# A change to a kernel

A Trainium2 kernel in Tile. Each change is traced through the code before it is run; then its result is given, and at the end why.

## The inputs

From the reference program:

~~~python
D_MODEL = 1024
BATCH = 1
SEQ = 256
DEPTH = 2
N_A_LAYERS = DEPTH // 2
N_B_LAYERS = DEPTH - N_A_LAYERS
EPS = 1e-6
NEG_INF = -1e30
ROPE_THETA = 10000.0
GLA_HEADS = 4
GLA_DK = D_MODEL // (2 * GLA_HEADS)
GLA_DV = D_MODEL // GLA_HEADS
GLA_GATE_RANK = 16
GLA_TAU = 16.0
GLA_CHUNK = 64
GLA_IN = 2 * GLA_HEADS * GLA_DK + 2 * GLA_HEADS * GLA_DV + GLA_GATE_RANK
NSA_HEADS = 16
NSA_KV_HEADS = 4
NSA_GROUP = NSA_HEADS // NSA_KV_HEADS
NSA_HEAD_DIM = D_MODEL // NSA_HEADS
CMP_BLOCK = 32
CMP_STRIDE = 16
CMP_HIDDEN = 4 * NSA_HEAD_DIM
SEL_BLOCK = 64
SEL_TOPK = 16
WINDOW = 512
NSA_QCHUNK = 32
NSA_IN = NSA_HEADS * NSA_HEAD_DIM + 3 * NSA_HEADS
NSA_KV_OUT = 6 * NSA_KV_HEADS * NSA_HEAD_DIM
FORCE_SCORE = 1e4
FFN_DIM = 2816
CONV_WIDTH = 3
gather_blocks = jax.vmap(jax.vmap(lambda blocks, ix: blocks[ix]))
DEPTH_2 = 1
CHUNK = 64
N_META = 16
D_MIX = D_MODEL
M_HEADS = 4
M_HEAD_DIM = (D_MIX // 2) // M_HEADS
M_WIDTH = M_HEADS * M_HEAD_DIM
CONV_W = 4
F_HEADS = 8
def setup_inputs(seed=0):
    out = dict(first_inputs(seed))
    for name, value in second_inputs(seed + 1).items():
        if name != "x":
            out[name + "_2"] = value
    return out
def setup_inputs(seed=0):
    import zlib
    import numpy as np
    out = dict(_drawn_inputs(seed))
    spreads = {}
    factors = {'gla_norm': 3.693,
     'kv_norm': 8.0,
     'cmp_pe_k': 8.0,
     'cmp_pe_v': 6.925,
     'norm_mix_2': 4.118,
     'b_igate_2': 64.0,
     'm_out_norm_2': 21.805,
     'f_q_norm_2': 8.0,
     'f_k_norm_2': 8.0,
     'norm_ffn_2': 22.996}
    for name, (base, spread) in spreads.items():
        noise = np.random.default_rng([zlib.crc32(name.encode()), seed]).standard_normal(out[name].shape)
        drawn = base * np.exp(spread * noise) if base else spread * noise
        out[name] = __import__('jax').numpy.asarray(drawn.astype(out[name].dtype))
    for name, factor in factors.items():
        out[name] = (out[name] * factor).astype(out[name].dtype)
    return out
~~~

## The kernel

This version passes the check below. Parts that the changes do not touch are left out, as marked.

~~~python
from contextlib import ExitStack
import concourse.bass as bass
import concourse.tile as tile
from concourse import mybir
F32 = mybir.dt.float32
F32R = mybir.dt.float32r
BF = mybir.dt.bfloat16
I32 = mybir.dt.int32
U32 = mybir.dt.uint32
AF = mybir.ActivationFunctionType
ALU = mybir.AluOpType
AX = mybir.AxisListType.X
PSUM = bass.MemoryType.PSUM
D = 1024
KT = 8
T = 256
# ... lines 17 to 19 left out
NF = FF // 128
# ... lines 21 to 37 left out
def prep(inp):
# ... lines 39 to 49 left out
    A = {}
    p = np.arange(128)[:, None]
    c = np.arange(128)[None, :]
    P0 = Pack()
# ... lines 54 to 142 left out
class Net:
    RAW, SPL = 4, 4
    TT = ((0, 128), (128, 128))
    TM = ((0, NMETA), (NMETA, 128), (NMETA + 128, 128))
    def __init__(self, tc, A, at, stack):
        self.tc, self.nc, self.A, self.at = tc, tc.nc, A, at
        self.es = stack
        self.k = 0
        self.bg = []
# ... lines 152 to 156 left out
        self.pp = stack.enter_context(tc.tile_pool(name="ps", bufs=8, space=PSUM))
        self.ident = self.t(self.cp, [128, 128])
        self.neg = self.t(self.cp, [128, 8])
        self.nc.gpsimd.memset(self.ident, 0.0)
        self.nc.gpsimd.affine_select(self.ident, self.ident, pattern=[[-1, 128]], compare_op=ALU.not_equal, fill=1.0, base=0,
                                     channel_multiplier=1)
        self.nc.gpsimd.memset(self.neg, -0.5)
    def pool(self, name, stack=None, side=None):
        return (stack or self.es).enter_context(self.tc.tile_pool(name=name, bufs=1, side=side, reuse_waits="tile"))
    def t(self, pool, shape, dt=F32, tag=None, bufs=None):
        self.k += 1
        kw = {}
        if tag:
            kw["tag"] = tag
        if bufs:
            kw["bufs"] = bufs
        return pool.tile(shape, dt, name=f"{tag or 'v'}_{self.k}", **kw)
    def ps(self):
        self.k += 1
        return self.pp.tile([128, 512], F32, name=f"ps_{self.k}", tag="ps")
    def consts(self, name, pool):
        n = self.A[name].shape[1]
        t = self.t(pool, [128, n])
        self.nc.scalar.dma_start(t, self.A[name])
        self.ctiles[name] = t
    def cc(self, what, src="c0"):
        a, b = self.at[src][what]
        return self.ctiles[src][:, a:b]
    def tick(self, n=1):
        for _ in range(n):
            while self.bg:
                try:
                    next(self.bg[0])
                    break
                except StopIteration:
                    self.bg.pop(0)
# ... lines 193 to 195 left out
    def unit(self, ap):
        nc = self.nc
        raw = self.t(self.wp, [128, 1024], F32, tag="raw", bufs=self.RAW)
        nc.sync.dma_start(raw, ap)
        hi = self.t(self.wp, [128, 1024], F32R, tag="whi", bufs=self.SPL)
        nc.scalar.activation(hi, raw, AF.Copy)
        lo = self.t(self.wp, [128, 1024], F32R, tag="wlo", bufs=self.SPL)
        nc.vector.tensor_sub(lo, raw, hi.bitcast(F32))
        return hi, lo
    def split(self, hi, lo, src):
        self.nc.scalar.activation(hi, src, AF.Copy)
        self.nc.vector.tensor_sub(lo, src, hi.bitcast(F32))
    def mm3(self, o, lh, ll, rh, rl, first, last):
        nc = self.nc
        nc.tensor.matmul(o, lh, rh, start=first, stop=False)
        nc.tensor.matmul(o, lh, rl, start=False, stop=False)
        nc.tensor.matmul(o, ll, rh, start=False, stop=last)
    def unit_w(self, ap, xh, xl, n, o):
        hi, lo = self.unit(ap)
        for k in range(KT):
            s = slice(k * 128, (k + 1) * 128)
            self.mm3(o, hi[:, s], lo[:, s], xh[:, k, :n], xl[:, k, :n], k == 0, k == KT - 1)
    def gemm_w(self, units, xh, xl, n, evac, per=1, ticks=1):
# ... lines 219 to 226 left out
    def gemm_t(self, units, xh, xl, tt, evac):
        for g in range(units.shape[0] // 4):
            ps = [self.ps() for _ in tt]
            for u in range(4):
                hi, lo = self.unit(units[4 * g + u])
# ... lines 232 to 241 left out
        self.nc.gpsimd.tensor_scalar(r, v, scale, EPS, op0=ALU.mult, op1=ALU.add)
# ... lines 243 to 249 left out
        nc.vector.tensor_scalar(v, v, scale, EPS, op0=ALU.mult, op1=ALU.add)
# ... lines 251 to 260 left out
        self.rp = self.pool(f"right{self.k}", self.right, "right")
# ... lines 262 to 268 left out
    def xt(self, pool=None, n=T, tag="xt"):
        return [self.t(pool or self.ap, [128, KT, n], F32R, tag=tag + c, bufs=1) for c in "hl"]
    def turn_half(self, xn, hi, lo, k, at):
# ... lines 272 to 274 left out
        src = p.rearrange("p (k t) -> p k t", k=4)
        self.split(hi[:, k:k + 4, at:at + 128], lo[:, k:k + 4, at:at + 128], src)
    class Norm:
# ... lines 278 to 297 left out
        def scale(self, t, i):
# ... lines 299 to 307 left out
        def turn(self, t, g, i=0):
            _, hi, lo = self.dests[i]
# ... lines 310 to 346 left out
    class Residual:
        def __init__(self, net, units, xh, xl):
            self.n, self.units, self.xh, self.xl = net, units, xh, xl
            self.ps = None
            self.done = 0
        def prod(self, ps, t, u, un):
            hi, lo = un
            for j in range(2):
                k, s = 2 * u + j, slice(512 * j, 512 * j + 512)
                a = slice(t * 128, t * 128 + 128)
                self.n.mm3(ps[t], self.xh[:, k, a], self.xl[:, k, a], hi[:, s], lo[:, s], k == 0, k == KT - 1)
        def step(self):
            if not self.ps:
                self.ps = [self.n.ps() for _ in range(2)]
            un = self.n.unit(self.units[self.done])
            for t in range(2):
                self.prod(self.ps, t, self.done, un)
            self.done += 1
        def finish(self, nrm, fill=None):
            n = self.n
            while self.done < 4:
                self.step()
                n.tick()
            for t in range(2):
                n.add_half(nrm, t, 0, self.ps[t])
            ps = [n.ps() for _ in range(2)]
            un = []
            for u in range(4):
                un.append(n.unit(self.units[4 + u]))
                self.prod(ps, 0, u, un[u])
            n.add_half(nrm, 0, 1, ps[0])
            nrm.start(0)
            self.prod(ps, 1, 0, un[0])
            self.prod(ps, 1, 1, un[1])
            nrm.turn(0, 0)
            self.prod(ps, 1, 2, un[2])
            nrm.turn(0, 1)
            self.prod(ps, 1, 3, un[3])
            n.add_half(nrm, 1, 1, ps[1])
            nrm.start(1)
            nrm.turn(1, 0)
            nrm.turn(1, 1)
    def lead(self, units, xh, xl, tt):
        un = [self.unit(units[u]) for u in range(4)]
        ps = [self.ps() for _ in tt]
        def prod(i):
            a = slice(tt[i][0], tt[i][0] + 128)
            for u in range(4):
                for j in range(2):
                    k, s = 2 * u + j, slice(512 * j, 512 * j + 512)
                    self.mm3(ps[i], xh[:, k, a], xl[:, k, a], un[u][0][:, s], un[u][1][:, s], k == 0, k == KT - 1)
        for i in range(len(tt) - 1):
            prod(i)
        def rest():
            prod(len(tt) - 1)
            return ps
        return rest
# ... lines 404 to 411 left out
        self.xh, self.xl = self.xt(n=L2)
# ... lines 413 to 419 left out
    def gla(self):
        nc = self.nc
        with ExitStack() as es:
# ... lines 423 to 428 left out
            xh, xl = self.xh, self.xl
# ... lines 430 to 445 left out
            def decays():
                z = self.t(sp, [128, 4, T])
                mn = self.t(sp, [128, 4, T])
                for h2 in range(2):
                    pz = self.ps()
                    for j in range(2):
# ... lines 452 to 454 left out
                        nc.scalar.activation(z[:, h], zs, AF.Abs, bias=ba[:, h:h + 1])
                        nc.vector.tensor_scalar(mn[:, h], zs, ba[:, h:h + 1], 0.0, op0=ALU.add, op1=ALU.min)
                nc.scalar.activation(z, z, AF.Exp, scale=-1.0)
                nc.scalar.activation(z, z, AF.Ln, bias=1.0)
                nc.vector.tensor_sub(z, mn, z)
                for h in range(4):
                    nc.vector.tensor_tensor_scan(b[:, h], ones, z[:, h], 0.0, op0=ALU.mult, op1=ALU.add)
# ... lines 462 to 465 left out
            def decay(m):
                n = 512 // m
                e = E[m] = self.t(sp, [128, 1024])
                ev, bv = view(e, m), view(bf, m)
                r = bv[:, :, 0, m - 1:m].to_broadcast([128, n, m])
                nc.vector.tensor_sub(ev[:, :, 0], r, bv[:, :, 0])
                nc.vector.tensor_sub(ev[:, :, 1], bv[:, :, 1], r)
                nc.scalar.activation(e, e, AF.Exp, scale=1.0 / 16.0)
            def evac_a(i, p):
                if i == 0:
                    nc.vector.tensor_copy(aT, p[:16, :T])
                    self.bg.append(decays())
                    return
                w, h = divmod(i - 1, 4)
                if w == 0:
                    nc.scalar.activation(qk[:, 0, h], p[:, :T], AF.Copy)
                else:
                    nc.scalar.activation(qk[:, 1, h], p[:, :T], AF.Copy, scale=128.0 ** -0.5)
            self.gemm_w(self.A["gla_a"], xh, xl, T, evac_a)
# ... lines 485 to 490 left out
            oh, ol = self.xt(sp)
            ss = self.t(sp, [128, 8])
            def products(m):
# ... lines 494 to 514 left out
                else:
                    mask = self.cc(f"m{m}", "cg") if m else self.ident
                    for t in range(2):
                        p = self.ps()
                        for h in range(4):
                            s = slice(t * 128, t * 128 + 128)
                            nc.tensor.matmul(p[:, h * 128:(h + 1) * 128], kk[:, h, s], qq[:, h, s], start=True, stop=True)
                        nc.vector.copy_predicated(att[:, t * 4:t * 4 + 4], mask[:, None, :].bitcast(U32).to_broadcast([128, 4, 128]),
                                                  p.rearrange("p (h t) -> p h t", h=4))
            def attention():
# ... lines 525 to 538 left out
                po = {}
                for t in range(2):
                    for h2 in range(2):
                        p = po[t, h2] = self.ps()
                        for j in range(2):
# ... lines 544 to 549 left out
                            nc.scalar.activation(sq, o, AF.Square, accum_out=ss[:, t * 4 + h:t * 4 + h + 1])
                    yield
                r = self.root(sp, ss, 8, 1.0 / 256)
                for t in range(2):
                    for h in range(4):
                        s = slice(h * 256, (h + 1) * 256)
                        nc.vector.scalar_tensor_tensor(on[:, t, s], po[t, h // 2][:, (h % 2) * 256:(h % 2 + 1) * 256], r[:, t * 4 + h:t * 4 + h + 1],
                                                       gg[:, s], op0=ALU.mult, op1=ALU.mult)
                    yield
                for t in range(2):
                    nc.vector.tensor_mul(on[:, t, :512], on[:, t, :512], rg[:, t, :512])
                    self.turn_half(on[:, t, :512], oh, ol, 0, t * 128)
                    yield
            def evac_b(g, ps):
                for t in range(2):
                    s = slice((g % 2) * 512, (g % 2) * 512 + 512)
# ... lines 566 to 569 left out
            self.bg.append(attention())
            self.gemm_t(self.A["gla_b"], xh, xl, self.TT, evac_b)
            self.drain()
            for t in range(2):
                nc.vector.tensor_mul(on[:, t, 512:], on[:, t, 512:], rg[:, t, 512:])
                self.turn_half(on[:, t, 512:], oh, ol, 4, t * 128)
            nrm = self.Norm(self, self.x, [("ffn0", self.xh, self.xl)])
            self.Residual(self, self.A["gla_o"], oh, ol).finish(nrm)
    def ffn(self, l, after, lead):
        nc = self.nc
        with ExitStack() as es:
            sp = self.pool(f"ffn{l}", es)
# ... lines 582 to 584 left out
            def evac(i, p):
                if i == 0:
                    self.close_right()
                    nrm.append(after())
                u = self.t(sp, [128, 2, T], tag="u", bufs=3)
                for j in range(2):
                    w = cw[:, i, j]
                    o, s = u[:, j], p[:, j * T:(j + 1) * T]
                    nc.scalar.activation(o, s, AF.Identity, bias=w[:, 3:4], scale=w[:, 2:3])
                    nc.vector.scalar_tensor_tensor(o[:, 1:], s[:, :T - 1], w[:, 1:2], o[:, 1:], op0=ALU.mult, op1=ALU.add)
                    nc.vector.scalar_tensor_tensor(o[:, 2:], s[:, :T - 2], w[:, 0:1], o[:, 2:], op0=ALU.mult, op1=ALU.add)
# ... lines 596 to 598 left out
                self.split(gh[:, i], gl[:, i], sg)
            nrm = []
            self.gemm_w(self.A[f"up{l}"], self.xh, self.xl, T, evac, per=2)
            nrm = nrm[0]()
            ps = [[self.ps() for _ in range(2)] for _ in range(2)]
            def prod(f, t, g):
                hi, lo = un[f]
                s, w = slice(t * 128, t * 128 + 128), slice(512 * g, 512 * g + 512)
                self.mm3(ps[t][g], gh[:, f, s], gl[:, f, s], hi[:, w], lo[:, w], f == 0, f == NF - 1)
            un = {}
# ... lines 609 to 614 stand in the diff
                self.tick()
            last = range(NF - LAST, NF)
            for f in last:
                un[f] = self.unit(self.A[f"dn{l}"][f])
                prod(f, 0, 0)
            self.add_half(nrm, 0, 0, ps[0][0])
            for f in last:
# ... lines 622 to 624 left out
            for f in last:
# ... lines 626 to 628 left out
            prod(last[0], 1, 1)
            prod(last[1], 1, 1)
            nrm.turn(0, 1)
            prod(last[2], 1, 1)
            prod(last[3], 1, 1)
            self.add_half(nrm, 1, 1, ps[1][1])
            nrm.start(1)
            self.rest = lead()
# ... lines 637 to 659 stand in the diff
            nc.gpsimd.tensor_copy(bid, self.ident)
            xh, xl, kh, kl = self.xh, self.xl, self.kh, self.kl
            kc = self.t(sp, [128, 2, 2, 16])
            vc = self.t(sp, [16, 256])
            vblk = self.t(sp, [128, 8, 2, 64])
            nc.gpsimd.memset(kc, 0.0)
            nc.gpsimd.memset(vc, 0.0)
            kT = self.t(sp, [128, 2, 2, T])
            qT = self.t(sp, [128, 8, T])
            qr = self.t(sp, [128, 8, T])
# ... lines 670 to 676 stand in the diff
                u = self.t(sp, [128, 2, T], tag="rp", bufs=1)
                nc.vector.tensor_mul(u, p.rearrange("p (j t) -> p j t", j=2), cn("sin")[:, None, :].to_broadcast([128, 2, T]))
                nc.gpsimd.tensor_mul(dst, raw, cn("cos")[:, None, :].to_broadcast([128, 2, T]))
                nc.vector.tensor_add(dst, dst, u)
            def rope_later(*a):
                yield
                rope(*a)
                yield
            xs = {}
            def spread(n, raw):
                yield
                xx = xs[n] = [self.t(sp, [128, 520]) for i in range(2)]
                nc.gpsimd.memset(xx[1][:, 512:], 0.0)
                for e in range(2):
                    p = self.ps()
                    nc.tensor.matmul(p, cn(f"dup{e}"), raw.rearrange("p j t -> p (j t)"), start=True, stop=True)
                    src = p.rearrange("p (j b s u) -> p j b s u", j=2, b=16, u=2)
                    for par in range(2):
                        r = slice(64 * par, 64 * par + 64)
                        for i in range(2):
                            nc.vector.tensor_add(xx[i][:, :512].rearrange("p (j e b s) -> p j e b s", j=2, e=2, s=8)[r, :, e],
                                                 src[r, :, :, :, par],
                                                 cn(f"pe{n}")[r, 8 * i:8 * i + 8][:, None, None, :].to_broadcast([64, 2, 16, 8]))
                yield
            def compress(n):
# ... lines 702 to 723 stand in the diff
                    for u in range(2):
                        nc.tensor.matmul(p[:, :64], cn("w2k")[:, u * 128:(u + 1) * 128], gT[:, u], start=u == 0, stop=u == 1)
                    for par in range(2):
                        r = slice(64 * par, 64 * par + 64)
                        nc.vector.tensor_copy(kc[r, :, par, :15], p[r, :64].rearrange("p (j u n) -> p j u n", j=2, u=2)[:, :, par, :15])
                    yield
                    return
                for h in range(4):
                    for u in range(2):
                        nc.tensor.matmul(p[:15, h * 64:(h + 1) * 64], gT[:, u, h * 16:h * 16 + 15], cn("w2v")[:, u * 64:(u + 1) * 64],
                                         start=u == 0, stop=u == 1)
                nc.vector.tensor_copy(vc[:15], p[:15, :256])
                yield
                p = self.ps()
                nc.tensor.matmul(p[:, :256], cn("rep")[:16], vc, start=True, stop=True)
                for j in range(2):
                    nc.vector.tensor_mul(vblk[:, 4 * j:4 * j + 4],
                                         p[:, j * 128:(j + 1) * 128].rearrange("p (u d) -> p u d", u=2)[:, None].to_broadcast([128, 4, 2, 64]),
                                         cn("blk").rearrange("p (g u) -> p g u", u=2)[:, :, :, None].to_broadcast([128, 4, 2, 64]))
                yield
            later = []
            def evac_kv(i, p):
                raw = self.t(sp, [128, 2, T], tag="kraw", bufs=2)
                nc.scalar.activation(raw.rearrange("p j t -> p (j t)"), p, AF.Copy)
                self.bg.insert(0, spread("kv"[i], raw) if i < 2 else rope_later(kT[:, i - 2], raw))
                if i < 2:
                    self.bg.append(compress("kv"[i]))
            ps = self.rest()
            for t in range(2):
                nc.scalar.activation(vs[:, t], ps[t], AF.Copy)
            sec = self.nrm.second()
            self.bg.append(sec)
# ... lines 756 to 772 stand in the diff
                for i in range(2):
                    for g in range(2):
                        f = 2 * i + g
                        nc.tensor.matmul(pc[i][32 * f:32 * f + 32, :T], kc[:, j].rearrange("p u n -> p (u n)"), qT[:, 4 * j + f],
                                         start=True, stop=True, tile_position=(0, 32 * f))
                    a = slice(64 * i, 64 * i + 64)
                    nc.scalar.activation(ct[a], pc[i][a, :T], AF.Copy)
                yield
                p = self.ps()
                for t in range(2):
                    nc.tensor.transpose(p[:, t * 128:(t + 1) * 128], ct[:, t * 128:(t + 1) * 128], self.ident)
# ... lines 784 to 787 left out
                mk = lambda n: cn(n).rearrange("p (t n) -> p t n", t=2)[:, :, None].to_broadcast(full)
                mb = m[:, :, None].to_broadcast([128, 16, 16])
# ... lines 790 to 792 left out
                nc.scalar.activation(sc, sc, AF.Exp)
# ... lines 794 to 797 left out
                nc.vector.reciprocal(m, m)
                m3 = m.rearrange("p (t h) -> p t h", t=2)
                nc.vector.tensor_mul(m3, m3, gt[:, :, 8 * j:8 * j + 8])
                nc.vector.tensor_mul(flat, flat, mb)
                yield
                p = self.ps()
                for t in range(2):
# ... lines 805 to 884 stand in the diff
            def query(f):
                i, j = divmod(f, 2)
                if j == 0:
                    qp[i] = self.ps()
                self.unit_w(qu[f], xh, xl, T, qp[i][:, j * T:(j + 1) * T])
                if j:
                    q = qT[:, 2 * i:2 * i + 2]
                    nc.scalar.activation(q.rearrange("p j t -> p (j t)"), qp.pop(i), AF.Copy, scale=0.125)
            def ropes(i):
                rope(qr[:, 2 * i:2 * i + 2], qT[:, 2 * i:2 * i + 2])
            for f in range(4):
                query(f)
# ... lines 897 to 938 stand in the diff
            res.finish(nrm)
    def before_mix2(self):
        nc = self.nc
        self.open_right(["fin", "mix2"])
        meta = self.t(self.rp, [NMETA, D])
        nc.scalar.dma_start(meta, self.A["meta"])
        def make():
            ss = self.t(self.rp, [NMETA, 1])
            sq = self.t(self.rp, [NMETA, D])
            nc.scalar.activation(sq, meta, AF.Square, accum_out=ss)
            r = self.rstd(self.rp, ss, 1, 1.0 / D)
            nc.vector.scalar_tensor_tensor(sq, meta, r, self.gains["mix2"][:NMETA], op0=ALU.mult, op1=ALU.mult)
            p = self.ps()
            for k in range(KT):
                nc.tensor.transpose(p[:, k * NMETA:(k + 1) * NMETA], sq[:, k * 128:(k + 1) * 128], self.ident[:NMETA, :NMETA])
            self.split(self.xh[:, :, :NMETA], self.xl[:, :, :NMETA], p[:, :KT * NMETA].rearrange("p (k t) -> p k t", k=KT))
            return self.Norm2(self, self.x, [("mix2", self.xh, self.xl)], NMETA)
        return make
    def mix2(self):
        nc = self.nc
        cm = lambda n: self.cc(n, "cm")
        with ExitStack() as es:
            sp = self.pool("mix2", es)
            self.consts("cm", sp)
# ... lines 963 to 965 left out
            nc.gpsimd.tensor_copy(bid, self.ident)
# ... lines 967 to 969 left out
            nc.vector.scalar_tensor_tensor(gqk, cm("g_q"), 0.125, cm("g_k"), op0=ALU.mult, op1=ALU.mult)
            xh, xl = self.xh, self.xl
# ... lines 972 to 975 left out
            gT = self.t(sp, [128, 3, 128])
# ... lines 977 to 985 left out
            yh, yl = self.xt(sp)
            E = [self.t(sp, [128, 4, T]) for _ in range(3)]
            STEPS = ((NMETA, 0), (128, 0), (128, 128))
            def gates(p):
                zb = self.t(sp, [128, L2])
                e = self.t(sp, [128, L2])
                nc.scalar.activation(zb, p[:, :L2], AF.Identity, bias=cm("bias"))
                nc.scalar.activation(e, zb, AF.Abs)
                nc.scalar.activation(e, e, AF.Exp, scale=-1.0)
                nc.scalar.activation(e, e, AF.Ln, bias=1.0)
                nc.vector.scalar_tensor_tensor(e, zb, 0.0, e, op0=ALU.min, op1=ALU.subtract)
                nc.vector.tensor_tensor_scan(G, ones, e, 0.0, op0=ALU.mult, op1=ALU.add)
                b0 = self.t(sp, [4, L2])
                nc.vector.tensor_copy(b0, G[32:36])
                nc.vector.tensor_sub(G[0:4], zb[0:4], b0)
                nc.vector.tensor_tensor_scan(b0, ones[0:4], G[0:4], 0.0, op0=ALU.mult, op1=ALU.max)
                nc.vector.tensor_copy(G[96:100], b0)
                self.split(Gh, Gl, G)
                for _ in range(4):
                    yield
                p = self.ps()
                for i, (a, n) in enumerate(TM):
                    nc.tensor.transpose(p[:n, i * 128:(i + 1) * 128], G[:, a:a + n], self.ident)
                nc.vector.tensor_copy(gT[:, 1:], p[:, 128:384].rearrange("p (i c) -> p i c", i=2))
                nc.vector.tensor_copy(gT[:NMETA, 0], p[:NMETA, 0:128])
                yield
                for h2 in range(2):
                    p = self.ps()
                    for j in range(2):
                        h = 2 * h2 + j
                        sl = sel[:, 8 + h:9 + h].to_broadcast([128, 128])
                        o = p[:, j * T:(j + 1) * T]
                        nc.tensor.matmul(o, sl, Gh[:, NMETA:], start=True, stop=False)
                        nc.tensor.matmul(o, sl, Gl[:, NMETA:], start=False, stop=True)
                        for i, (rows, c0) in enumerate(STEPS):
                            nc.vector.tensor_scalar(E[i][:rows, h, c0:], o[:rows, c0:], gT[:rows, i, h:h + 1], 0.0,
                                                    op0=ALU.subtract, op1=ALU.max)
                    yield
            def weights():
                for i, (rows, c0) in enumerate(STEPS):
                    e = E[i][:rows, :, c0:]
                    nc.scalar.activation(e, e, AF.Exp, scale=-1.0)
                    if i:
                        d = E[i][:, :, c0:c0 + 128]
                        nc.gpsimd.tensor_mul(d, d, cm("upper")[:, None, :].to_broadcast([128, 4, 128]))
                yield
                for h in range(4):
# ... lines 1033 to 1037 left out
                    for (rows, c0), e, src in zip(STEPS, E, (pm[:NMETA, :T], p[:, :T], p[:, T:T + 128])):
                        e = e[:rows, h, c0:]
                        nc.vector.scalar_tensor_tensor(e, src, 128.0 ** -0.5, e, op0=ALU.mult, op1=ALU.mult)
                    yield
            cq = cm("cqk").rearrange("p (f j) -> p f j", j=4)
            def evac_w(i, p):
                if i == 0:
                    self.bg.append(gates(p))
# ... lines 1046 to 1050 left out
                nc.scalar.activation(o, s, AF.Copy, scale=w[:, 3:4])
                for j in (2, 1, 0):
                    d = 3 - j
                    nc.vector.scalar_tensor_tensor(o[:, d:], s[:, :L2 - d], w[:, j:j + 1], o[:, d:], op0=ALU.mult, op1=ALU.add)
                nc.scalar.activation(mT[:, i], o, AF.Silu)
            def head_norm(ps, tt, dst, gain):
# ... lines 1057 to 1064 left out
                for i, p in enumerate(ps):
                    f = self.t(sp, [128, 8, 64], tag="fn", bufs=3)
                    nc.vector.tensor_mul(f, p.rearrange("p (h d) -> p h d", h=8),
                                         r[:, 8 * i:8 * i + 8][:, :, None].to_broadcast([128, 8, 64]))
                    fs.append(f)
                yield
                o = 0
                for f, (a, m) in zip(fs, tt):
                    q = self.ps()
                    for j in range(4):
                        nc.tensor.transpose(q[:, j * 128:j * 128 + m], f[:m, 2 * j:2 * j + 2].rearrange("p h d -> p (h d)"),
                                            self.ident[:m, :m])
                    src = q.rearrange("p (j t) -> p j t", j=4)[:, :, :m]
                    if gain is None:
                        nc.scalar.activation(dst[:, :, o:o + m], src, AF.Copy)
                    else:
                        nc.scalar.activation(dst[:, :, o:o + m], src, AF.Copy, scale=gain)
                    o += m
                yield
            mm = lambda o, l, rr, first=False, last=False: nc.tensor.matmul(o, l, rr, start=first, stop=last, skip_group_check=True)
            FP, FT, FO = {}, {}, {}
            def fox(h):
                f, par = divmod(h, 2)
                r = slice(64 * par, 64 * par + 64)
                b = self.ps()
                o1, o0 = b[:, :L2], b[:, L2:L2 + 144]
                mm(o1, fqT[r, f, 128:], fkT[r, f], True)
# ... lines 1092 to 1123 left out
            def fox_v(h):
                f, par = divmod(h, 2)
# ... lines 1126 to 1128 left out
                po = FO[f]
# ... lines 1130 to 1145 left out
            def mlstm():
# ... lines 1147 to 1149 left out
                po = []
# ... lines 1151 to 1201 left out
            bg = self.bg
# ... lines 1203 to 1214 left out
            res = self.Residual(self, self.A["m_o"], yh, yl)
# ... lines 1216 to 1223 left out
    def peer(self, out):
        nc = self.nc
        NB = 16
        x, xh, xl = self.x, self.xh, self.xl
        with ExitStack() as es:
# ... lines 1229 to 1266 left out
            def gates_batch(half, b, op):
# ... lines 1268 to 1275 left out
                for i in range(3):
                    a = self.t(op, full, BF, tag=f"A{i}", bufs=2)
                    (nc.vector if i == 0 else nc.gpsimd).tensor_mul(a, eq, gTs[i][:, None, ts].to_broadcast(full))
                    Ap.append(a)
# ... lines 1280 to 1289 left out
            with ExitStack() as es2:
                kp = self.pool("topk", es2)
                i16 = self.t(kp, [128, 16, 64], BF)
                nc.gpsimd.iota(i16, pattern=[[1, 16], [0, 64]], base=0, channel_multiplier=0, allow_small_or_imprecise_dtypes=True)
                keys = self.t(kp, [128, 16, 128])
                nc.scalar.dma_start(keys.rearrange("p h n -> p (h n)"), self.A["p_k"])
                sco = {}
                val = self.t(kp, [128, 2, 8, 2, 16])
                idx = self.t(kp, [128, 2, 8, 2, 16], U32)
                top = self.t(kp, [128, 2, 8, 16])
                pos = self.t(kp, [128, 2, 8, 16], U32)
                def top16(v, ix, src, n):
                    nc.vector.max(v[:, 0:8], src)
                    nc.vector.max_index(ix[:, 0:8], v[:, 0:8], src)
                    rest = self.t(kp, [128, n], tag=f"rest{n}", bufs=2)
                    nc.vector.match_replace(rest, v[:, 0:8], src, -3.0e38)
                    nc.vector.max(v[:, 8:16], rest)
                    nc.vector.max_index(ix[:, 8:16], v[:, 8:16], rest)
                def tops(h):
# ... lines 1309 to 1314 left out
                    sc = self.t(kp, [128, 2, 2, 128], tag="sco", bufs=2)
# ... lines 1316 to 1321 left out
                    for t in range(2):
                        cand = self.t(kp, [128, 16, 16], tag="cand", bufs=2)
                        nc.vector.tensor_add(cand, val[:, t, h, 0][:, :, None].to_broadcast([128, 16, 16]),
                                             val[:, t, h, 1][:, None, :].to_broadcast([128, 16, 16]))
                        top16(top[:, t, h], pos[:, t, h], cand.rearrange("p a b -> p (a b)"), 256)
                        yield
                def finish():
                    full = [128, 16, 16]
                    t3 = top.rearrange("p t h k -> p (t h) k")
                    sm = self.t(kp, [128, 16])
                    nc.vector.tensor_copy(sm, t3[:, :, 0])
                    nc.vector.tensor_sub(t3, t3, sm[:, :, None].to_broadcast(full))
                    nc.scalar.activation(t3, t3, AF.Exp)
                    nc.vector.tensor_reduce(sm, t3, axis=AX, op=ALU.add)
                    nc.vector.reciprocal(sm, sm)
                    nc.vector.tensor_mul(t3, t3, sm[:, :, None].to_broadcast(full))
                    yield
                    part = []
                    for w in range(2):
                        pi = self.t(kp, [128, 256], I32, tag="pi", bufs=1)
# ... lines 1342 to 1346 left out
                        pb = self.t(kp, [128, 2, 128], BF)
                        nc.vector.tensor_copy(pb.rearrange("p t k -> p (t k)"), pi)
                        part.append(pb)
                    ib = self.t(kp, [128, 2, 8, 2, 16], BF)
                    nc.vector.tensor_copy(ib.rearrange("p t h u k -> p (t h u k)"), idx.rearrange("p t h u k -> p (t h u k)"))
                    yield
                    for w in range(2):
                        ex = self.t(kp, [128, 2, 128], tag="ex", bufs=1)
                        for t in range(2):
                            for hh in range(2):
                                c = slice(64 * hh, 64 * hh + 64)
                                eq = self.t(kp, [128, 16, 64], BF, tag="seq", bufs=1)
                                nc.vector.tensor_tensor(eq, i16, part[w][:, t, c][:, None, :].to_broadcast([128, 16, 64]), op=ALU.is_equal)
                                e4 = eq.rearrange("p a (h k) -> p a h k", h=4)
                                i4 = ib[:, t, 4 * hh:4 * hh + 4, w].rearrange("p h a -> p a h")
                                nc.vector.tensor_mul(e4, e4, i4[:, :, :, None].to_broadcast([128, 16, 4, 16]))
# ... lines 1363 to 1368 left out
                        for t in range(2):
                            nc.tensor.transpose(p[:, t * 128:(t + 1) * 128], ex[:, t], self.ident)
                        nc.vector.tensor_copy((iT, jT)[w], p[:, :T])
                    p = self.ps()
                    for t in range(2):
                        nc.tensor.transpose(p[:, t * 128:(t + 1) * 128], top[:, t].rearrange("p h k -> p (h k)"), self.ident)
                    rest = self.t(kp, [128, T], tag="ex", bufs=1)
# ... lines 1376 to 1383 left out
                for h in range(8):
                    for p2 in range(2):
                        p = self.ps()
                        self.unit_w(self.A["p_q"][2 * h + p2], xh, xl, T, p[:, :T])
                        q = qT[h, p2] = self.t(kp, [128, T], tag="qT", bufs=4)
                        nc.scalar.activation(q, p[:, :T], AF.Copy)
                        self.tick()
                    if h == 7:
                        self.close_right()
                    self.bg.append(tops(h))
# ... lines 1394 to 1396 left out
                self.bg.append(finish())
# ... lines 1398 to 1400 left out
            hb = self.pool("peerh2", es)
            op = self.pool("onehot", es)
            def phase(fs, half=None):
                n = len(fs)
                bb = list(range(T // NB)) if half is not None else []
                for i, f in enumerate(fs):
                    f()
                    while bb and len(bb) > (T // NB) * (n - 3 - i) / (n - 2):
                        gates_batch(half, bb.pop(0), op)
# ... lines 1410 to 1413 left out
            H.pop(0)
# ... lines 1415 to 1417 left out
            last = {}
            for i, (t, g) in enumerate(((0, 0), (0, 1), (1, 0), (1, 1))):
                for c in range(128 - VL, 128):
                    if i == 0:
                        last[c] = v_load(c)
                    v_prod(c, *last[c], t, g)
                o = x[:, t, g * 512:(g + 1) * 512]
                nc.vector.tensor_add(o, ys[t, g], o)
                nc.sync.dma_start(out[t * 128:(t + 1) * 128, g * 512:(g + 1) * 512], o)
def tile_network(tc, A, at, out):
    with ExitStack() as es:
# ... lines 1429 to 1436 stand in the diff
def kernel(**inputs):
    import numpy as np
    import concourse.bacc as bacc
    from concourse.bass_utils import run_bass_kernel_spmd
    arrays, at = prep(inputs)
    nc = bacc.Bacc("TRN2", target_bir_lowering=False, num_devices=1)
    arrays = {"in_" + k: np.ascontiguousarray(v) for k, v in arrays.items()}
    A = {k[3:]: nc.dram_tensor(k, v.shape, mybir.dt.from_np(v.dtype), kind="ExternalInput").ap() for k, v in arrays.items()}
# ... lines 1445 to 1449 left out
~~~

## The check

Each version is built for the chip and then run in the instruction-level simulator with its race detector on. The run must end, and the outputs must be finite and agree with the reference within bounds. A version can fail by a data race, a semaphore race, a deadlock, NaN or inf, wrong values, a read of memory that it has not written, or a refusal by the build. The simulator fills memory that was never written with NaN and refuses most reads of bytes that still belong to an earlier tile. Tile gives a tile its slot at its first write; tiles of one tag take their slots in the order in which the code first writes them, while other ready work may be reordered; a deadlock over slots is found when the kernel is built.

## Change 1, to the kernel above

~~~diff
--- before.py
+++ after.py
@@ -609,6 +609,8 @@
             LAST = 4
             for f in range(NF - LAST):
                 un[f] = self.unit(self.A[f"dn{l}"][f])
+                if l == 0 and f % 2:
+                    self.load_w1(f // 2)
                 for t in range(2):
                     for g in range(2):
                         prod(f, t, g)
@@ -637,23 +639,23 @@
             nrm.turn(1, 0)
             nrm.turn(1, 1)
             self.nrm = nrm
+    def load_w1(self, i):
+        if i < 8:
+            n, i = "kv"[i // 4], i % 4
+            w = self.w1[n, i] = self.t(self.rp, [128, 4, 256])
+            self.nc.sync.dma_start(w, self.A[f"cw1{n}"][:, 4 * i:4 * i + 4])
     def before_nsa(self):
         self.open_right(["kv", "mix1"])
+        self.consts("cn", self.kp)
         self.kh, self.kl = self.xt(self.rp, tag="kt")
+        self.w1 = {}
         return lambda: self.Norm(self, self.x, [("kv", self.kh, self.kl), ("mix1", self.xh, self.xl)])
     def nsa(self):
         nc = self.nc
         cn = lambda n: self.cc(n, "cn")
         with ExitStack() as es:
             sp = self.pool("nsa", es)
-            self.consts("cn", sp)
-            w1 = []
-            def load_w1(n, i):
-                w = self.t(sp, [128, 4, 256], tag="w1", bufs=4)
-                nc.sync.dma_start(w, self.A[f"cw1{n}"][:, 4 * i:4 * i + 4])
-                w1.append(w)
-            for i in range(4):
-                load_w1("k", i)
+            w1 = self.w1
             bcm = self.t(sp, [128, 128], BF)
             bid = self.t(sp, [128, 128], BF)
             nc.gpsimd.tensor_copy(bcm, cn("causal"))
@@ -670,7 +672,7 @@
             vs = self.t(sp, [128, 2, 512])
             gt = self.t(sp, [128, 2, 48])
             pcT = self.t(sp, [128, 2, T])
-            oh, ol = self.xt(sp)
+            mm = lambda o, l, rr, first=False, last=False: nc.tensor.matmul(o, l, rr, start=first, stop=last, skip_group_check=True)
             def rope(dst, raw):
                 p = self.ps()
                 nc.tensor.matmul(p, cn("rot"), raw.rearrange("p j t -> p (j t)"), start=True, stop=True)
@@ -702,22 +704,13 @@
                 xx = xs[n]
                 ph = self.ps()
                 for jj in range(16):
-                    i = jj // 8
-                    nc.tensor.matmul(ph[:64, :256], xx[i].rearrange("p (n s) -> p n s", s=8)[:, i:i + 64, jj % 8], w1[0][:, jj % 4],
-                                     start=jj == 0, stop=jj == 15)
+                    src = xx[jj // 8].rearrange("p (n s) -> p n s", s=8)[:, jj // 8:jj // 8 + 64, jj % 8]
+                    for u in range(2):
+                        mm(ph[:, u * 64:(u + 1) * 64], w1[n, jj // 4][:, jj % 4, u * 128:(u + 1) * 128], src, jj == u == 0, jj == 15)
                     if jj % 4 == 3:
-                        w1.pop(0)
-                        if n == "k":
-                            load_w1("v", jj // 4)
                         yield
-                ge = self.t(sp, [64, 256], tag="ge", bufs=1)
-                nc.scalar.activation(ge, ph[:64, :256], AF.Gelu_apprx_tanh)
-                yield
-                p = self.ps()
-                for u in range(2):
-                    nc.tensor.transpose(p[:, u * 64:u * 64 + 64], ge[:, u * 128:(u + 1) * 128], self.ident[:64, :64])
                 gT = self.t(sp, [128, 2, 64], tag="geT", bufs=1)
-                nc.vector.tensor_copy(gT.rearrange("p u n -> p (u n)"), p[:, :128])
+                nc.scalar.activation(gT.rearrange("p u n -> p (u n)"), ph[:, :128], AF.Gelu_apprx_tanh)
                 yield
                 p = self.ps()
                 if n == "k":
@@ -756,17 +749,20 @@
             self.gemm_w(self.A["kv_a"], kh, kl, T, evac_kv, per=2, ticks=2)
             for _ in sec:
                 pass
-            hi, lo = self.unit(self.A["nsa_q"][0])
             p = self.ps()
-            for t in range(2):
-                a = slice(t * 128, t * 128 + 128)
-                for k in range(KT):
-                    s = slice(k * 128, k * 128 + 48)
-                    self.mm3(p[:, t * 48:(t + 1) * 48], xh[:, k, a], xl[:, k, a], hi[:, s], lo[:, s], k == 0, k == KT - 1)
-            gf = gt.rearrange("p t c -> p (t c)")
-            nc.scalar.activation(gf, p[:, :96], AF.Exp, scale=-1.0)
-            nc.vector.tensor_scalar(gf, gf, 1.0, None, op0=ALU.add)
-            nc.vector.reciprocal(gf, gf)
+            self.unit_w(self.A["nsa_q"][0], xh, xl, T, p[:, :T])
+            def gates(p):
+                e = self.t(sp, [48, T])
+                nc.scalar.activation(e, p[:48, :T], AF.Exp, scale=-1.0)
+                yield
+                p = self.ps()
+                for t in range(2):
+                    nc.tensor.transpose(p[:, t * 48:(t + 1) * 48], e[:, t * 128:(t + 1) * 128], self.ident[:48, :48])
+                gf = gt.rearrange("p t c -> p (t c)")
+                nc.vector.tensor_scalar(gf, p[:, :96], 1.0, None, op0=ALU.add)
+                nc.vector.reciprocal(gf, gf)
+                yield
+            self.bg.append(gates(p))
             def comp(j):
                 pc = [self.ps() for _ in range(2)]
                 ct = self.t(sp, [128, T], tag="ct", bufs=1)
@@ -805,80 +801,90 @@
                     nc.tensor.transpose(p[:, t * 128:(t + 1) * 128], sc[:, t].rearrange("p h n -> p (h n)"), self.ident)
                 nc.scalar.activation(pcT[:, j], p[:, :T], AF.Copy)
                 yield
-            S, PT, PO = {}, {}, {}
+            S, SC, PT, PO, P0 = {}, {}, {}, {}, {}
             def scores(h):
                 f, par = divmod(h, 2)
                 j = f // 4
                 r = slice(64 * par, 64 * par + 64)
                 b1, b0 = self.ps(), self.ps()
-                mm = lambda o, l, rr, first=False, last=False: nc.tensor.matmul(o, l, rr, start=first, stop=last, skip_group_check=True)
                 for br in range(2):
                     mm(b1[:, br * 256:(br + 1) * 256], qr[r, f, 128:], kT[r, br, j], br == 0)
                 mm(b1.rearrange("p (u k) -> p u k", u=2)[:, :, 128:], bid, bcm[:, None, :].to_broadcast([128, 2, 128]), last=True)
                 for br in range(2):
                     mm(b0[:, br * 128:(br + 1) * 128], qr[r, f, :128], kT[r, br, j, :128], br == 0)
                 mm(b0[:, :256], bid, bcm[:, None, :].to_broadcast([128, 2, 128]), last=True)
-                m = self.t(sp, [128, 2, 2], tag="sm", bufs=3)
-                s = self.t(sp, [128, 2, 2], tag="ssum", bufs=3)
+                m = self.t(s2, [128, 2, 2], tag="sm", bufs=3)
+                if par == 0:
+                    SC[f] = self.t(s2, [128, 2, 2, 2], tag="ssum", bufs=3)
+                s = SC[f]
                 pr = {}
                 for t, b, n in ((1, b1, 256), (0, b0, 128)):
                     bv = b[:, :2 * n].rearrange("p (u k) -> p u k", u=2)
                     nc.vector.tensor_reduce(m[:, t], bv, axis=AX, op=ALU.max)
                     nc.vector.tensor_scalar(m[:, t], m[:, t], -1.0, None, op0=ALU.mult)
-                    q = pr[t] = self.t(sp, [128, 2, n], tag=f"p{t}", bufs=2)
+                    q = pr[t] = self.t(s2, [128, 2, n], tag=f"p{t}", bufs=3)
                     for br in range(2):
-                        nc.scalar.activation(q[:, br], bv[:, br], AF.Exp, bias=m[:, t, br:br + 1], accum_out=s[:, t, br:br + 1])
-                nc.vector.reciprocal(s, s)
-                nc.vector.tensor_mul(s, s, gt[:, :, 16:48].rearrange("p t (b h) -> p t b h", b=2)[:, :, :, h])
-                for t in (1, 0):
-                    for br in range(2):
-                        nc.vector.tensor_scalar(pr[t][:, br], pr[t][:, br], s[:, t, br:br + 1], None, op0=ALU.mult)
+                        nc.scalar.activation(q[:, br], bv[:, br], AF.Exp, bias=m[:, t, br:br + 1], accum_out=s[:, t, br, par:par + 1])
                 S[h] = pr
+                if par:
+                    nc.vector.reciprocal(s, s)
+                    nc.vector.tensor_mul(s, s, gt[:, :, 16:48].rearrange("p t (b f h) -> p t b f h", b=2, h=2)[:, :, :, f])
             def turned(h):
+                f, par = divmod(h, 2)
                 pr = S.pop(h)
-                p1, p0 = self.ps(), self.ps()
+                p1 = self.ps()
                 for c in range(2):
                     for br in range(2):
                         nc.tensor.transpose(p1[:, (2 * c + br) * 128:(2 * c + br + 1) * 128], pr[1][:, br, c * 128:(c + 1) * 128], self.ident)
+                if par == 0:
+                    P0[f] = self.ps()
+                p0 = P0[f]
                 for br in range(2):
-                    nc.tensor.transpose(p0[:, br * 128:(br + 1) * 128], pr[0][:, br], self.ident)
-                t1 = self.t(sp, [128, 2, 2, 128], tag="pt1", bufs=2)
-                t0 = self.t(sp, [128, 2, 128], tag="pt0", bufs=2)
+                    nc.tensor.transpose(p0[:, (2 * par + br) * 128:(2 * par + br + 1) * 128], pr[0][:, br], self.ident)
+                t1 = PT[h] = self.t(s2, [128, 2, 2, 128], tag="pt1", bufs=3)
                 nc.scalar.activation(t1.rearrange("p c u k -> p (c u k)"), p1, AF.Copy)
-                nc.vector.tensor_copy(t0.rearrange("p u k -> p (u k)"), p0[:, :256])
-                PT[h] = t1, t0
-            def values(h):
-                f, par = divmod(h, 2)
+                if par:
+                    t0 = PT[f, 0] = self.t(s2, [128, 2, 2, 128], tag="pt0", bufs=2)
+                    nc.vector.tensor_copy(t0.rearrange("p h u k -> p (h u k)"), p0)
+            def values(f):
                 j = f // 4
-                t1, t0 = PT.pop(h)
-                mm = lambda o, l, rr, first=False, last=False: nc.tensor.matmul(o, l, rr, start=first, stop=last, skip_group_check=True)
-                if par == 0:
-                    PO[f] = self.ps()
-                po = PO[f]
-                r = slice(64 * par, 64 * par + 64)
-                hk = 2 * j + par
-                for br in range(2):
-                    c = slice(br * 256 + hk * 64, br * 256 + hk * 64 + 64)
-                    mm(po[r, 128:T], vs[:, 0, c], t1[:, 0, br], br == 0)
-                    mm(po[r, :128], vs[:, 0, c], t0[:, br])
-                    mm(po[r, 128:T], vs[:, 1, c], t1[:, 1, br])
-                if par == 1:
-                    mm(po[:, :T], vblk[:, f].rearrange("p u d -> p (u d)"), pcT[:, j], last=True)
-                    self.split(oh[:, f], ol[:, f], PO.pop(f)[:, :T])
-            def heads(a, b):
-                for h in range(a, b):
-                    scores(h)
-                    yield
-                    if h >= 2:
-                        values(h - 2)
-                    if h >= 1:
-                        turned(h - 1)
-                    yield
-                if b == 16:
-                    values(14)
-                    turned(15)
-                    yield
-                    values(15)
+                po = self.ps().rearrange("p (t u h d) -> p t u h d", t=2, u=2, h=2)
+                t0 = PT.pop((f, 0))
+                for par in range(2):
+                    t1 = PT.pop(2 * f + par)
+                    hk = 2 * j + par
+                    for br in range(2):
+                        c = slice(br * 256 + hk * 64, br * 256 + hk * 64 + 64)
+                        mm(po[:, 1, br, par], t1[:, 0, br], vs[:, 0, c], par == br == 0)
+                        mm(po[:, 1, br, par], t1[:, 1, br], vs[:, 1, c])
+                        mm(po[:, 0, br, par], t0[:, par, br], vs[:, 0, c], last=True)
+                u = self.t(s2, [128, 2, 2, 2, 64], tag="ou", bufs=2)
+                fl = lambda a: a.rearrange("p t u h d -> p (t u h) d")
+                nc.vector.tensor_mul(fl(u), fl(po), SC.pop(f).rearrange("p t u h -> p (t u h)")[:, :, None].to_broadcast([128, 8, 64]))
+                o = PO[f] = self.t(s2, [128, 2, 128], tag="os", bufs=2)
+                nc.gpsimd.tensor_add(o.rearrange("p t (h d) -> p t h d", h=2), u[:, :, 0], u[:, :, 1])
+            def outs(f):
+                o = PO.pop(f)
+                p = self.ps()[:, :T]
+                mm(p, vblk[:, f].rearrange("p u d -> p (u d)"), pcT[:, f // 4], True)
+                for t in range(2):
+                    mm(p[:, t * 128:(t + 1) * 128], o[:, t], self.ident, last=True)
+                self.split(oh[:, f], ol[:, f], p)
+            def heads():
+                LA = 1
+                for h in range(16 + 2 * LA + 3):
+                    if h < 16:
+                        scores(h)
+                        yield
+                    i = h - LA
+                    if 0 <= i < 16:
+                        turned(i)
+                    i = h - LA - 2
+                    if 0 <= i < 16 and i % 2 == 0:
+                        values(i // 2)
+                    i = h - LA - 4
+                    if 0 <= i < 16 and i % 2 == 0:
+                        outs(i // 2)
                     yield
             qu = self.A["nsa_q"][1:]
             qp = {}
@@ -897,42 +903,42 @@
                 self.tick()
                 if f == 2:
                     ropes(0)
-            res = self.Residual(self, self.A["nsa_o"], oh, ol)
             self.drain()
             self.close_right()
             self.open_right(["ffn1"])
-            hg = heads(0, 16)
+            s2 = self.pool("nsa2", es)
+            oh, ol = self.xt(s2)
+            res = self.Residual(self, self.A["nsa_o"], oh, ol)
             c0, c1 = comp(0), comp(1)
-            step = lambda g: next(g, None)
+            self.bg += [c0, c1]
+            hg = heads()
+            step = lambda: next(hg, None)
             query(4)
             ropes(1)
-            step(c0)
-            step(hg)
+            self.tick()
+            step()
+            step()
             query(5)
-            step(c0)
-            step(hg)
-            step(hg)
+            self.tick()
+            step()
+            step()
+            self.tick()
             query(6)
             ropes(2)
-            step(c0)
-            step(hg)
+            self.tick()
+            step()
+            step()
             query(7)
-            step(c0)
-            step(c1)
-            step(hg)
-            step(hg)
+            self.tick()
+            step()
+            step()
             ropes(3)
-            step(c1)
-            for i in range(3):
-                step(hg)
-                step(hg)
-                if i < 2:
-                    step(c1)
-            for h in range(6, 16):
-                step(hg)
-                if h in (8, 11, 14):
+            for h in range(4, 16):
+                self.tick()
+                step()
+                if h in (9, 12, 15):
                     res.step()
-                step(hg)
+                step()
             for _ in hg:
                 pass
             nrm = self.Norm(self, self.x, [("ffn1", self.xh, self.xl)])
@@ -1429,8 +1435,10 @@
         n = Net(tc, A, at, es)
         n.begin()
         n.gla()
-        n.ffn(0, n.before_nsa, lambda: n.lead(A["kv_b"], n.kh, n.kl, n.TT))
-        n.nsa()
+        with ExitStack() as es2:
+            n.kp = n.pool("nsac", es2)
+            n.ffn(0, n.before_nsa, lambda: n.lead(A["kv_b"], n.kh, n.kl, n.TT))
+            n.nsa()
         n.ffn(1, n.before_mix2, lambda: n.lead(A["m_t"], n.xh, n.xl, n.TM))
         n.mix2()
         n.peer(out)
~~~

### Trace

1. The diff, hunk by hunk.
 - ffn: for `l == 0` and odd `f`, `self.load_w1(f // 2)` issues a sync DMA.
 - `load_w1`/`before_nsa`: eight `[128,4,256]` tiles in `self.rp`, keyed `(n, i)`; `cn` moves to `self.kp`; `self.w1 = {}`.
 - nsa head: the four-slot `w1` ring is removed.
 - `oh, ol` move to a later pool; `mm` is hoisted.
 - `compress`: hidden units become the output partitions, one bank `ph[:, :128]`; the `ge` transposes go.
 - gates: `unit_w` plus a generator with `e [48,T]`, filling `gt`.
 - attention: pool `s2`; dicts `SC`, `P0`; tags `ssum`, `p0/p1`, `pt0/pt1`, `ou`, `os`; `values(f)` per head pair, new `outs(f)`.
 - schedule: `self.bg += [c0, c1]` and ticks in place of explicit steps.
 - top level: pool `nsac` around ffn 0 and nsa.

2. Are all eight weight tiles loaded? FFN_DIM 2816 gives NF = 22 (the definition of FF is left out), and `range(NF - LAST)` is 0..17. Odd f = 1, 3, ..., 17 give i = 0..8; i = 8 is refused by `if i < 8`. i = 0 is ("k",0), i = 3 ("k",3), i = 4 ("v",0), i = 7 ("v",3). The source slice `4*i:4*i+4` is the old one. `self.w1` exists by then, since `after()` runs in `evac` at i == 0 of the up projection. Readers sit in `compress`, and `self.drain()` precedes `close_right()`, so rp outlives them. The removed ring's `pop(0)` and reload go together; nothing waits on them now.

3. Is `cn` present before its reads? `self.consts("cn", self.kp)` sets `ctiles` in ffn 0; the first read, `cn("causal")`, is in nsa. `n.kp` opens before ffn and closes after nsa, outside both of their pools. `s2` enters `es` after `sp`, so closing is last-in first-out.

4. Compress. `src` is `xx[jj // 8]` viewed as 65 x 8, taking 64 columns: `[128,64]`. The stationary operand is `[128,128]`, the output `ph[:, u*64:...]`. `jj == u == 0` is true only for the first matmul. At jj=0, u=1 there is no start, but the first start cleared the whole bank's bits in all four quadrants, so columns 64..127 are overwritten; jj=1 onward adds. The Trainium skill's PSUM page gives this idiom for disjoint columns, with matmuls in program order. At jj=15 both halves are complete. Gelu reads only 0..127, and `gT[hidden, u, n]` is the layout the old transpose produced. `ph` and `gT` are legal for ScalarE.

5. Gates. `unit_w` writes all 128 rows of `p[:, :T]`; rows 0..47 hold the columns that were formerly `k*128 .. +48`. The transpose of `e[:, t*128:...]` with `ident[:48,:48]` gives `[128,48]`, so 96 columns are written and 96 read. VectorE adds 1 and inverts. The generator is last in `bg`; does anything read `gt` before it runs? `comp` and `scores` are started after `self.drain()`. Its first PSUM tile is held alongside one `ph`, one `qp` and short-lived tiles, under eight, and its Exp depends on no later tile. Closed.

6. Scores. `s` is `[128, t, br, par]`; even and odd heads fill disjoint columns through `accum_out`, eight in all, before `reciprocal` at par = 1. The gate index is 16 + 16b + 2f + h, equal to the old 16 + 16b + head. Softmax weights are now unnormalised until after the value product, which is linear, so the values are unchanged.

7. Turned. P0 receives columns 0..255 at par 0 and 256..511 at par 1; the second transpose may clear bits but not data, and the copy comes after both. The flat order (par, br, k) matches `[128,2,2,128]`.

8. Values. The bank is (t,u,h,d) = 2·2·2·64 = 512. Start occurs once, at par = br = 0 on t = 1. Every other first touch finds a clear bit and overwrites; the second key chunk of t = 1 adds. All eight 64-column pieces are written. The scale tile broadcasts in the same (t,u,h) order. The multiply has one PSUM input; the following `gpsimd.tensor_add` touches only SBUF. `outs`: vblk times pcT starts `[128,256]`, then `o[:, t]` against the identity adds o transposed, rows h·64+d, matching vblk's (u d).

9. Slots, by hand. Iteration h runs scores(h), turned(h-1), values((h-3)/2), outs((h-5)/2).
 - h=3: turned(2) makes the third live `pt1` (0, 1, 2) before values(0) pops two; bufs = 3 holds.
 - h=4: `pt0` of f = 1 follows the release of f = 0.
 - h=5: values(1) makes `os` of f = 1 while f = 0 waits for outs(0); bufs = 2 holds.
 - `ssum` has at most two live; `p0/p1` two of three.
 - Last: h=17 values(7), h=19 outs(7), and the range ends at 20.
 - PSUM held across steps: P0 one, residual two from h=9, qp one earlier; the rest is transient. No slot cycle.

10. `comp(1)` reads `qT[:, 4 + f]` up to qT[7], written only by query(7). Can a tick start c1 earlier? `tick` on StopIteration pops and immediately advances the next generator. Four ticks precede query(7): one after query(4), two after query(5), one after query(6). With three yields, the fourth tick would end c0 and run c1's first segment too soon; with four, c1 starts at the fifth tick, after query(7). Three yields are printed; lines 784-787, 790-792 and 794-797 are left out. The old schedule gave each generator exactly four steps (`if i < 2: step(c1)` caps c1), which fits four yields, although it also runs with three. This is not settled by print.

11. Remaining query order: ropes(1) needs qT[2:4], from query(3); ropes(2) needs query(5); ropes(3) needs query(7). Eight `step()` calls cover heads 0..3, whose qr 0 and 1 come from ropes(0) and ropes(1). outs(0) at h=5 follows c0's end. Closed.

12. Space: ffn 0 gains 32 KiB in rp plus `cn`; nsa loses the 16 KiB ring. The width of `cn` and several pools are left out, so no total forms. Phase 0 is a large user of SBUF, and a refusal is possible.

13. Weighing: the arithmetic, accumulation bits, slots and new operands all close. The riskiest new access is c1's read of qT[6:8]; the fifth `self.tick()` after `query(7)` closes it if comp has a fourth yield, as the old step counts suggest. Space is second. The forecast is a pass, with these two reservations.

Verdict before the run: it passes the check (chance of passing: 66 in 100).

### Result

The version read memory that it had not written, or went out of bounds.

~~~text
RuntimeError: Attempt to read data for sbuf tensor xth_629_4011 (id: 524) accessed memory that's potentially conflicting with
  - v_80_492 (line 173, 
~~~

## Trying a fix

The message, cut after `v_80_492 (line 173,`, refuses a read of `xth_629_4011` on bytes still belonging to `v_80_492`. The number 629 and the tag fit `oh`, the likely tile. In `heads`, `outs(f)` writes `oh[:, f]` in iteration 2f + 5, after its `scores` yield. Eight early `step()` calls finish iterations 0 to 3, so each later pass covers its own iteration. At pass 15 the first `step()` ends at `scores(15)`; the third `res.step()` then reads k = 4, 5, but `outs(5)` runs only in the second `step()`. The tuple `(9, 12, 15)`, with `res.step()` between the steps, set it off. A repair must put that read after `outs(5)`. Swapping the two calls does so; at 9 and 12 `outs(1)` and `outs(3)` have run, and `finish` follows all heads.

~~~diff
--- before.py
+++ after.py
@@ -937,7 +937,7 @@
                 self.tick()
                 step()
+                step()
                 if h in (9, 12, 15):
                     res.step()
-                step()
             for _ in hg:
                 pass
~~~

With the swap, pass 15 writes both planes of column 5 before the third residual step reads them, and Tile can order the reads after the writes. No tile is added. The two residual banks are taken slightly later, beside one `P0` bank and transient ones, within eight. Had `comp(1)` read `qT` too early, an earlier refusal would be expected, so that doubt is small. What remains is a fault hidden in later arithmetic; a pass is likely. Chance of passing: 88 in 100.

The patched version passed the check.

The run confirms that the patched version passes the check; it was not run on a chip. The swap cures the fault: `outs(5)` now precedes the third `res.step()`. It gives up the placement of residual products between `scores(h)` and the turning step. At 9 and 12 that move was not needed, and neither was tested alone. The "after its `scores` yield" of the try holds for `outs(0)` to `outs(5)`; trips 17 and 19, of `outs(6)` and `outs(7)`, have no such yield, and `finish` comes after both. Moving only the third call, to after the second `step()` of 15, would also serve.

## Why change 1 failed

The rule is the code's own order: a read issued ahead of its producer has no write to wait for. Before the change, the split of f came in the second step of h = 2f + 3, so column 5 was written at 13, ahead of the third call at 14.

A chip would give wrong values: the matmuls would take stale bytes, and the later `outs(5)` cannot correct the sum (not run).

The trace in hindsight. No step visited the reads made by `res.step()`. Step 9 counted "residual two from h=9" as PSUM banks and "h=19 outs(7)" as a slot event, but never set the two schedules side by side.

`prod`, `heads()` and `if h in (9, 12, 15):` settle it. The change delayed each column by two trips and the last call by one.

Step 13 was therefore wrong that the new operands all close, and it ranked the wrong access as riskiest. Step 11 also has a slip that did no harm: `qr` 0 and 1 both come from `ropes(0)`. The two reservations, c1's read of `qT` and the space, stand on lines that the repair leaves alone, and the patched version passed; neither was a fault in the check.

To carry over. When a change moves a generator's writes, or a call outside it that reads them, recompute for every such reader which trip and which half-step issues the last column read, and compare that with the call's exact place in the trip.
